# A change to a kernel

A Trainium2 kernel in Tile. Each change is traced through the code before it is run; then its result is given, and at the end why.

## The inputs

From the reference program:

~~~python
D_MODEL = 1024
BATCH = 1
SEQ = 256
DEPTH = 2
M_HEADS = 4
M_HEAD_DIM = 256
M_WIDTH = M_HEADS * M_HEAD_DIM
M_CHUNK = 128
CONV_WIDTH = 5
ATT_SLOTS = 8
ATT_HEAD_DIM = 64
ATT_PATTERNS = ((128, 1), (512, 4), (2048, 16))
N_PATTERNS = 3
ATT_HEADS = ATT_SLOTS * N_PATTERNS
ATT_WIDTH = ATT_HEADS * ATT_HEAD_DIM
ATT_OUT = ATT_SLOTS * ATT_HEAD_DIM
D_FF = -(-8 * D_MODEL // (3 * 256)) * 256
DN_ALPHA = (2 * DEPTH) ** 0.25
DN_BETA = (8 * DEPTH) ** -0.25
LN_EPS = 1e-5
NEG = -1e30
IN_SECTIONS = (2 * M_WIDTH, M_WIDTH, M_WIDTH, 4 * M_HEADS, 3 * ATT_WIDTH, 2 * D_MODEL)
N_IN = sum(IN_SECTIONS)
CTX_LEN = 256
GRID_W = 64
N_MIXERS = 4
MLP_HIDDEN = 4 * D_MODEL
N_MOD = 6
NORM_EPS = 1e-6
NEG_INF = -1e30
ATTN_HEADS = 16
ATTN_KV_HEADS = 4
ATTN_GROUP = ATTN_HEADS // ATTN_KV_HEADS
HEAD_DIM = D_MODEL // ATTN_HEADS
WINDOW = 128
ATTN_BLOCK = 128
ROPE_BASE = 10000.0
ROPE_AXIS_DIM = HEAD_DIM // 2
ROPE_FREQS = ROPE_AXIS_DIM // 2
GLA_HEADS = 4
GLA_VAL_DIM = D_MODEL
def setup_inputs(seed=0):
    out = dict(first_inputs(seed))
    for name, value in second_inputs(seed + 1).items():
        if name != "x":
            out[name + "_2"] = value
    return out
def setup_inputs(seed=0):
    import zlib
    import numpy as np
    out = dict(_drawn_inputs(seed))
    spreads = {}
    factors = {'conv_w': 5.326,
     'conv_b': 58.199,
     'gn_w': 8.0,
     'b_ada': 5.21,
     'g_pre_mix_2': 4.575,
     'g_post_mix_2': 6.206,
     'g_pre_mlp_2': 6.005,
     'g_post_mlp_2': 6.824,
     'attn_sink_2': 8.0,
     'gla_gate_bias_2': 3.632,
     'gla_g_norm_2': 40.021}
    for name, (base, spread) in spreads.items():
        noise = np.random.default_rng([zlib.crc32(name.encode()), seed]).standard_normal(out[name].shape)
        drawn = base * np.exp(spread * noise) if base else spread * noise
        out[name] = jnp.asarray(drawn.astype(out[name].dtype))
    for name, factor in factors.items():
        out[name] = (out[name] * factor).astype(out[name].dtype)
    return out
~~~

## The kernel

This version passes the check below. Parts that the changes do not touch are left out, as marked.

~~~python
import math
from contextlib import ExitStack
import numpy as np
import concourse.bass as bass
import concourse.tile as tile
from concourse import mybir
from concourse.masks import make_identity
F32 = mybir.dt.float32
F32R = mybir.dt.float32r
BF16 = mybir.dt.bfloat16
AF = mybir.ActivationFunctionType
ALU = mybir.AluOpType
# ... lines 13 to 23 left out
def plan():
    g = []
    def ws(key, w, l, c0):
        g.append((key, w, l, "ws", 0, c0))
    def nat(key, w, l, r0, c0):
        g.append((key, w, l, "nat", r0, c0))
# ... lines 30 to 33 left out
        for hf in range(2):
            for kp in range(4):
                nat(("awo", st, hf, kp), "attn_w_o_2", 0, kp * 256, hf * 512)
    def mi(q, st):
        for i in range(8):
            ws(("mi", 0, q * 8 + i, st), "w_mlp_in_2", 0, (q * 8 + i) * 128)
    def mo(q, st):
        for hf in range(2):
            for kp in range(4):
                nat(("mo", 0, q, hf, kp, st), "w_mlp_out_2", 0, q * 1024 + kp * 256, hf * 512)
    for l in range(2):
# ... lines 45 to 52 left out
        g.append((("gates", l), "w_in", l, "gates", 0, C_G))
        for qd in range(2):
            for which in range(2):
                for p in range(3):
                    for j in range(2):
                        ws(("at", l, qd, which, p, j), "w_in", l, a_col(which, p, qd * 4 + j * 2))
# ... lines 59 to 61 left out
        for h in range(4):
            for which in range(2):
                for d in range(2):
                    ws(("qk", l, h, which, d), "w_in", l, C_QK + which * 1024 + h * 256 + d * 128)
            for j in range(2 * h, 2 * h + 2):
                ws(("o", l, j), "w_in", l, C_O + j * 128)
            for kind, j in EXTRA[h]:
                if kind == "br":
                    ws(("br", l, j), "w_in", l, C_BR + j * 128)
                else:
                    g.append((("wb", l, j), "w_b", l, "wsb", 0, j * 256))
        for j in range(8):
            ws(("wa", l, j), "w_a", l, j * 128)
        for j in range(8):
            ws(("wo", l, j), "w_out", l, j * 128)
        if l == 0:
            for cb in (2, 0, 1):
                qkv(1, cb)
        else:
            mi(0, 1)
        for n, i in FF:
            if n == 1:
                ws(("w1", l, i), "w1", l, i * 128)
                ws(("w3", l, i), "w3", l, i * 128)
            else:
                g.append((("w2", l, i), "w2", l, "row", i * 128, 0))
        if l == 0:
            awo(1)
        else:
            mo(0, 1)
            mi(1, 1)
    for cb in (2, 0, 1):
        qkv(0, cb)
    mo(1, 1)
    awo(0)
    mi(2, 1)
    for q in range(3):
        mi(q, 0)
        mo(q, 0 if q < 2 else 2)
    mi(3, 2)
    for st in range(2):
        mo(3, st)
    for h in range(4):
        ws(("gq", h), "gla_w_in_2", 0, h * 128)
    for j in range(2):
        ws(("gg", j), "gla_w_in_2", 0, 2048 + j * 128)
    g.append((("gdown",), "gla_w_gate_down_2", 0, "gdown", 0, 0))
    for h in range(4):
        ws(("gk", h), "gla_w_in_2", 0, 512 + h * 128)
# ... lines 111 to 118 stand in the diff
    for n, i in LAST:
        if n == "mi":
            ws(("mi", 1, i), "w_mlp_in_2", 1, i * 128)
        else:
            g.append((("mo", 1, i), "w_mlp_out_2", 1, "row", i * 128, 0))
    n = len(g)
    for w in ("w_ada", "w_mod_2"):
        for l in range(2):
            for v in ADA_ORDER:
                for j in range(8):
                    g.append(((w, l, v, j), w, l, "colT", 0, v * 1024 + j * 128))
    return g, n
FF = [e for i in range(NFF - 2) for e in ((1, i), (2, i - 1)) if e[1] >= 0]
FF += [(1, NFF - 2), (1, NFF - 1)] + [(2, i) for i in range(NFF - 3, NFF)]
LAST = [e for i in range(30) for e in (("mi", i), ("mo", i - 1)) if e[1] >= 0]
LAST += [("mi", 30), ("mi", 31), ("mo", 29), ("mo", 30), ("mo", 31)]
EXTRA = ([("br", 8), ("br", 9)], [("br", j) for j in (10, 11, 12, 13)], [("br", 14), ("br", 15), ("wb", 0), ("wb", 1)],
         [("wb", 2), ("wb", 3)] + [("br", j) for j in range(8)])
ADA_ORDER = (1, 0, 2, 4, 3, 5)
PLAN, NMAIN = plan()
GIDX = {e[0]: i for i, e in enumerate(PLAN)}
def pack_weights(inp):
    out = np.empty((len(PLAN), 128, 1024), np.float32)
    for i, (key, w, l, kind, r0, c0) in enumerate(PLAN):
        W = inp[w][l]
        if kind == "ws":
            out[i] = W[:, c0:c0 + 128].reshape(8, 128, 128).transpose(1, 0, 2).reshape(128, 1024)
        elif kind == "nat":
            out[i] = W[r0:r0 + 256, c0:c0 + 512].reshape(2, 128, 512).transpose(1, 0, 2).reshape(128, 1024)
        elif kind == "wsb":
            out[i] = W[r0:r0 + 512, c0:c0 + 256].reshape(4, 128, 256).transpose(1, 0, 2).reshape(128, 1024)
        elif kind == "colT":
            out[i] = W[:, c0:c0 + 128].T
        elif kind == "row":
            out[i] = W[r0:r0 + 128, c0:c0 + 1024]
        elif kind == "gates":
# ... lines 155 to 163 left out
def cols(v):
    v = np.asarray(v, np.float32).reshape(-1)
    return v.reshape(-1, 128).T
def pack_vecs(inp):
    parts, n = [], 0
    def add(name, a):
# ... lines 170 to 172 left out
        parts.append(a)
    for l in range(2):
        add(("b_ada", l), cols(inp["b_ada"][l]))
        for nm in ("ln1_g", "ln1_b", "ln2_g", "ln2_b", "gn_w", "conv_b", "conv_w"):
            add((nm, l), cols(inp[nm][l]))
# ... lines 178 to 180 left out
    for l in range(2):
        for nm in ("b_mod_2", "g_pre_mix_2", "g_post_mix_2", "g_pre_mlp_2", "g_post_mlp_2"):
            add((nm, l), cols(inp[nm][l]))
    add("gla_gate_bias_2", cols(inp["gla_gate_bias_2"]))
    add("gla_g_norm_2", cols(inp["gla_g_norm_2"]))
# ... lines 186 to 231 left out
def host(inp):
    inp = {k: np.asarray(v) for k, v in inp.items()}
    r = {"w": pack_weights(inp), "vec": pack_vecs(inp), "x": np.ascontiguousarray(inp["x"][0][ORDER]),
         "abias": attention_bias(), "mmask": mlstm_masks(), "rope": rope_tables(), "bmask": block2_masks(),
         "c": np.ascontiguousarray(np.concatenate([cols(inp[k]) for k in ("c", "c_2", "c_ctx_2")], 1)),
# ... lines 237 to 248 left out
class Lazy:
    def __init__(self, f):
        self.f = f
    def __getitem__(self, k):
        return self.f(k)
class Costs:
    def __init__(self, engine, count):
        self._engine, self._count = engine, count
    def __getattr__(self, name):
        f = getattr(self._engine, name)
        def call(*a, **k):
            self._count(name, a, k)
            return f(*a, **k)
        return call
class Core:
    SLACK = 2600
    def __init__(self, nc):
        self._nc = nc
        self.pe = self.dve = 0.0
        self.tensor = Costs(nc.tensor, self._tensor)
        self.vector = Costs(nc.vector, self._vector)
    def __getattr__(self, name):
        return getattr(self._nc, name)
    def _tensor(self, name, a, k):
        out = a[0]
        n = math.prod(out.shape[1:])
        if name == "transpose":
            self.pe += 109
        elif a[1].dtype == F32R:
            self.pe += max(107, n / 2.4 + 2)
        else:
            self.pe += max(math.prod(a[1].shape[1:]), n) * 0.836 + 2
    def _vector(self, name, a, k):
        x = k.get("in0", k.get("in_", k.get("data1")))
        if x is None:
            x = a[0]
        self.dve = max(self.dve, self.pe - self.SLACK) + 90 + math.prod(x.shape[1:]) / 0.96
# ... lines 286 to 291 stand in the diff
        self.tc, self.nc, self.i, self.o = tc, Core(tc.nc), i, o
        nc = self.nc
        pool = lambda name, bufs, **k: ctx.enter_context(tc.tile_pool(name=name, bufs=bufs, **k))
        self.const = c = pool("const", 1)
        self.wp = pool("wp", 4)
        self.ps = pool("ps", 2, space=PSUM)
        self.p4, self.p2 = pool("p4", 1), pool("p2", 1)
        self.p = pool("p", 1)
        nc.gpsimd.memset(self.p4.tile([128, 112], F32, name="gap"), 0.0)
        self.cur = self.nload = self.nhi = self.nlo = 0
        self.raws, self.hi, self.W = {}, {}, {}
        self.bg, self.deferred = [], []
        self.filler = iter(())
        self.kv, self.on = [None, None], [None, None]
        self.mix_filler = [self.ctx_qkv, self.ctx_in]
        self.mlp_filler = [self.ctx_out, self.ctx_mlp]
        self.adaq, self.ada_left, self.adaraw = [], {}, {}
        self.room = -250
        self.hold = False
        self.vec = c.tile([128, i["vec"].shape[1]], F32, name="vec")
        self.ident = c.tile([128, 128], F32, name="ident")
        make_identity(tc.nc, self.ident)
        self.identr = c.tile([128, 128], F32R, name="identr")
        nc.vector.tensor_copy(out=self.identr, in_=self.ident)
        self.ones = c.tile([128, 1], F32, name="ones")
        nc.vector.memset(self.ones, 1.0)
        self.mhalf = c.tile([128, 16], F32, name="mhalf")
        nc.vector.memset(self.mhalf, -0.5)
        self.x = None
    def V(self, name):
        o, n = VOFF[name]
        return self.vec[:, o:o + n]
    def mmb(self):
        return self.ps.tile([128, 512], F32, tag="mm", name="mm", bufs=2)
    def aux(self):
        return self.ps.tile([128, 512], F32, tag="aux", name="aux", bufs=4)
# ... lines 328 to 345 left out
    def G(self, key):
# ... lines 347 to 351 left out
    def ahead(self, n):
        nc = self.nc
        while True:
# ... lines 355 to 372 left out
    def gran(self, key, mm, post=None):
        self.run_deferred()
        w = self.G(key)
        mm(*w)
        if post is not None:
            self.later(1, post)
        self.tick()
    def later(self, n, fn):
        self.deferred.append([n, fn])
    def run_deferred(self):
        for d in self.deferred:
            d[0] -= 1
        ready = [d for d in self.deferred if d[0] <= 0]
        self.deferred = [d for d in self.deferred if d[0] > 0]
        for d in ready:
            d[1]()
    def flush(self):
        while self.deferred:
            self.run_deferred()
    def add(self, gen, delay=0):
# ... lines 393 to 396 left out
        self.bg.append(run())
    def tick(self, main=True):
        live = []
        for g in self.bg:
            try:
                next(g)
                live.append(g)
# ... lines 404 to 406 left out
        if main:
            if self.adaq and not self.hold and self.nc.late < self.room:
                self.ada_step()
    def until(self, cond):
        n = 0
        while not cond():
            self.run_deferred()
            self.tick(False)
            n += 1
            assert n < 1000
        return n
    def drain(self):
        self.flush()
        self.until(lambda: not self.bg)
        self.flush()
    def ada_queue(self, w, l, v, j, cs, bias):
        self.adaq.append((w, l, v, j, cs, bias))
        self.ada_left[(w, l, v)] = self.ada_left.get((w, l, v), 0) + 1
    def ada_load(self, n, tile=None):
        for it in self.adaq[:n]:
# ... lines 427 to 431 left out
    def ada_step(self, ahead=3):
        nc = self.nc
        self.ada_load(ahead)
        w, l, v, j, cs, bias = self.adaq.pop(0)
        g = self.adaraw.pop((w, l, v, j))
        for c, dst in cs:
            junk = g if c is cs[-1][0] else self.p.tile([128, 1024], BF16, tag="junk", name="junk", bufs=1)
            nc.vector.tensor_tensor_reduce(out=junk, in0=g, in1=c, scale=1.0, scalar=0.0, op0=ALU.mult, op1=ALU.add,
                                           accum_out=dst[:, j:j + 1])
        self.ada_left[(w, l, v)] -= 1
        if self.ada_left[(w, l, v)] == 0 and bias is not None:
            for c, dst in cs:
                nc.vector.tensor_tensor(out=dst, in0=dst, in1=bias, op=ALU.add)
    def ada_need(self, w, l, v):
        while self.ada_left[(w, l, v)] > 0:
            self.ada_step()
# ... lines 448 to 454 left out
    def spread(self, n):
        return self.bcast_cols(self.silu[:, n * 8:n * 8 + 8], "silu")
# ... lines 457 to 467 left out
    def first_ws(self, keys, out, act, between=None):
# ... lines 469 to 473 left out
        for n, key in enumerate(keys):
            self.HI, self.LO = (a - n for a in ahead)
            self.gran(key, lambda wh, wl: (w.append((wh, wl)), part(n, range(6))))
# ... lines 477 to 498 left out
    def last_nat(self, key, act, banks, done):
        w, ahead = [], (self.HI, self.LO)
        for kp in (2, 3):
            self.HI, self.LO = (a + 2 - kp for a in ahead)
            self.gran(key(kp), lambda wh, wl: (w.append((wh, wl)), self.mm_nat(kp, act, banks, (0,))(wh, wl)))
        done(0)
        for _ in range(3):
# ... lines 506 to 569 left out
    def start(self, x):
# ... lines 571 to 585 left out
        uT, _ = self.t4x4("uT")
# ... lines 587 to 594 left out
        def operand(kp):
            js = slice(2 * kp, 2 * kp + 2)
            for _ in range(4):
                self.ada_step(0)
# ... lines 599 to 615 left out
        for kp in range(4):
            for pt in range(4):
                self.LOAD, self.HI, self.LO = (5 if pt else 4, 3, 2) if kp < 3 else normal
                if pt < 3:
                    self.gran(("va", 0, pt, kp), self.mm_nat(kp, ue, banks[pt]), self.va_out(va, pt, banks[pt]) if kp == 3 else None)
                else:
                    self.gran(("vm", 0, 0, kp), self.mm_nat(kp, ub, banks[3]), self.v1_out(v1, 0, banks[3]) if kp == 3 else None)
# ... lines 623 to 636 left out
    def v1_out(self, v1, h, banks):
        def post():
            for b in range(2):
                self.nc.scalar.activation(out=v1[b][:, h * 2:h * 2 + 2, 0:256], in_=self.pair(banks[b]), func=AF.Copy)
        return post
    def va_out(self, va, pt, banks):
        def post():
# ... lines 644 to 649 left out
        return post
    def setup(self, ah):
# ... lines 652 to 660 left out
        for _ in range(4):
# ... lines 662 to 666 left out
        for n in (1, 2):
            c.append(self.spread(n))
            yield
        m = self.mods = [self.const.tile([128, 2, 48], F32, name=f"mods{l}") for l in range(2)]
        for l in range(2):
            for v in ADA_ORDER:
                vs = slice(v * 8, v * 8 + 8)
                dst = [(c[0], m[l][:, 0, vs])]
                if l == 0 or v < 2:
                    dst.append((c[1], m[l][:, 1, vs]))
# ... lines 677 to 679 left out
        self.adaq = [e for e in self.adaq if early(e)] + [e for e in self.adaq if not early(e)]
# ... lines 681 to 703 left out
    def norm_to_u(self, src, st, cols, T, turn=False):
        nc = self.nc
        s, t, ag, ab = cols
# ... lines 707 to 724 left out
        to = natural if turn else lambda t: t
# ... lines 726 to 733 left out
        def keep():
            for n in range(4):
                for j in (2 * n, 2 * n + 1):
                    nc.scalar.activation(out=to(ah[j]), in_=half(j), func=AF.Identity, scale=ag[:, j:j + 1], bias=ab[:, j:j + 1])
                kept.append(n)
# ... lines 739 to 741 left out
        self.until(lambda: len(kept) == 4)
# ... lines 743 to 747 left out
    def layer1(self, l, uT, ah, va, v1):
# ... lines 749 to 751 left out
        if va is None:
            va = [self.t4("va", (128, 2, 512)) for _ in range(3)]
            for pt in range(3):
                banks = [self.aux(), self.aux()] if pt == 1 else [self.mmb(), self.mmb()]
                for kp in range(4):
                    self.gran(("va", l, pt, kp), self.mm_nat(kp, ue, banks), self.va_out(va, pt, banks) if kp == 3 else None)
        gt = {}
        ps = self.mmb()
        Z = self.t1("gz")
        self.gran(("gates", l), self.mm_ws(ps[:, 0:256], uT),
                  lambda ps=ps: nc.scalar.activation(out=natural(Z), in_=permuted(ps[:, 0:256]), func=AF.Identity, bias=self.V(("b_gates", l))))
        self.add(self.gates(l, Z, gt))
        ybT, ybt = self.t4x4("ybT", 4)
        ybdone = []
        for qd in range(2):
            qk = [self.t4("qk", (128, 2, 2, 256)) for _ in range(3)]
            for which in range(2):
                for pt in range(3):
                    ps = self.mmb()
                    def post(ps=ps, pt=pt, which=which, qk=qk):
                        nc.scalar.activation(out=qk[pt][:, which], in_=self.pair(ps), func=AF.Copy,
                                             scale=-0.125 if which == 0 else 1.0)
                    for j in range(2):
                        self.gran(("at", l, qd, which, pt, j), self.mm_ws(ps[:, j * 256:(j + 1) * 256], uT), post if j == 1 else None)
# ... lines 776 to 778 left out
        for h in range(made, 2):
            banks = [self.mmb(), self.mmb()]
            for kp in range(4):
                self.gran(("vm", l, h, kp), self.mm_nat(kp, ub, banks), self.v1_out(v1, h, banks) if kp == 3 else None)
# ... lines 783 to 789 left out
        for h in range(4):
            qk = self.t4("mqk", (128, 2, 2, 256))
            cdone = []
            for which in range(2):
                ps = self.mmb()
                for d in range(2):
                    self.gran(("qk", l, h, which, d), self.mm_ws(ps[:, d * 256:(d + 1) * 256], uT),
                              (lambda ps=ps, a=(l, h, which, qk, cdone): self.conv_start(ps, *a)) if d else None)
            self.add(self.head(l, h, qk, cdone, v1, gt, so, gn, yat, ydone))
            ps = self.mmb()
            def post(ps=ps, h=h):
                so[h] = self.p.tile([128, 2, 256], F32, tag="so", name="so", bufs=2)
                nc.scalar.activation(out=so[h], in_=self.pair(ps), func=AF.Tanh, scale=0.5)
            for j in range(2 * h, 2 * h + 2):
                self.gran(("o", l, j), self.mm_ws(ps[:, (j % 2) * 256:(j % 2) * 256 + 256], uT), post if j % 2 else None)
            for kind, j in EXTRA[h]:
                if l == 0 and h == 3 and (kind, j) == ("br", 6):
                    self.add(self.ctx_h())
                if kind == "br":
# ... lines 809 to 812 left out
                    def post(ps=ps, n=j // 2):
                        nc.scalar.activation(out=sg(n), in_=self.pair(ps), func=AF.Tanh, scale=0.5)
                    self.gran(("br", l, j), self.mm_ws(ps[:, (j % 2) * 256:(j % 2) * 256 + 256], uT), post if j % 2 else None)
# ... lines 816 to 818 left out
                if j == 0:
                    self.until(lambda: len(ybdone) == 2)
# ... lines 821 to 825 left out
                def post(j=j, ps=ps):
                    nc.vector.scalar_tensor_tensor(out=mb.pair[j], in0=sg(4 + j), scalar=1.0, in1=self.pair(ps), op0=ALU.add, op1=ALU.mult)
                self.gran(("wb", l, j), mm, post)
        yaT = Lazy(lambda j: yat[j // 2][:, j % 2])
        mT, mt = self.t4x4("mT")
        for j2 in range(4):
            ps = self.mmb()
            def post(j2=j2, ps=ps):
# ... lines 834 to 837 left out
            if j2 == 0:
                self.until(lambda: len(ydone) >= 3)
                self.first_ws([("wa", l, 0), ("wa", l, 1)], ps, lambda k: yaT[k], lambda: self.until(lambda: len(ydone) == 4))
                self.later(1, post)
# ... lines 842 to 844 left out
            for jj in range(2):
                self.gran(("wa", l, j2 * 2 + jj), self.mm_ws(ps[:, jj * 256:(jj + 1) * 256], yaT), post if jj == 1 else None)
        if l:
            self.flush()
# ... lines 849 to 853 left out
        cols = self.affine(l, 3, 4, (self.V(("ln1_g", l)), self.V(("ln1_b", l))))
# ... lines 855 to 865 left out
        for j in range(8):
# ... lines 867 to 869 left out
            def post(j=j, ps=ps):
# ... lines 871 to 876 left out
            elif j == 1:
                self.later(1, post)
            else:
                self.gran(("wo", l, j), self.mm_ws(out, mT), post if j % 2 else None)
# ... lines 881 to 887 left out
        self.flush()
# ... lines 889 to 892 left out
        u2, ah2 = self.norm_to_u(nat, st, cols, [self.trb, self.trb, self.aux, self.aux], l == 1)
# ... lines 894 to 899 left out
        for n, i in FF:
            if n == 1:
                ps = self.mmb()
                def post(i=i, ps=ps):
# ... lines 904 to 911 left out
                self.gran(("w1", l, i), self.mm_ws(ps[:, 0:256], u2))
                self.gran(("w3", l, i), self.mm_ws(ps[:, 256:512], u2), post)
            else:
# ... lines 915 to 924 left out
                if i == NFF - 3:
                    self.flush()
# ... lines 927 to 931 left out
                self.gran(("w2", l, i), mm)
        self.flush()
# ... lines 934 to 954 left out
        for _ in range(n):
# ... lines 956 to 1022 left out
    def attention_out(self, qd, c, ybt, ybdone):
        while c["done"] < 4:
# ... lines 1025 to 1028 left out
        ybdone.append(qd)
    def gates(self, l, Z, out):
        nc = self.nc
        yield
        gi, gf, e = (self.t2(n, (4, 2, 256)) for n in ("gi", "gf", "ge"))
        for n in range(2):
            nc.scalar.activation(out=gi[:, n], in_=Z[n * 64:n * 64 + 4], func=AF.Copy)
            nc.scalar.activation(out=gf[:, n], in_=Z[n * 64 + 32:n * 64 + 36], func=AF.Copy)
        nc.scalar.activation(out=e, in_=gf, func=AF.Abs)
        nc.scalar.activation(out=e, in_=e, func=AF.Exp, scale=-1.0)
        nc.scalar.activation(out=e, in_=e, func=AF.Ln, bias=1.0)
        yield
        nc.vector.scalar_tensor_tensor(out=gf, in0=gf, scalar=0.0, in1=e, op0=ALU.min, op1=ALU.subtract)
        B = self.t2("gB", (4, 2, 256))
        one = self.ones[0:4, 0:1].to_broadcast([4, 256])
        nc.vector.tensor_tensor_scan(out=B[:, 0], data0=one, data1=gf[:, 0], initial=0.0, op0=ALU.mult, op1=ALU.add)
        nc.vector.tensor_tensor_scan(out=B[:, 1, ::-1], data0=one, data1=gf[:, 1, ::-1], initial=0.0, op0=ALU.mult, op1=ALU.add)
        nc.vector.tensor_tensor(out=gi, in0=gi, in1=B, op=ALU.subtract)
        M = self.t2("gM", (4, 2, 256))
        nc.vector.tensor_tensor_scan(out=M[:, 0], data0=gi[:, 0], data1=gi[:, 0], initial=-3e38, op0=ALU.max, op1=ALU.max)
        nc.vector.tensor_tensor_scan(out=M[:, 1, ::-1], data0=gi[:, 1, ::-1], data1=gi[:, 1, ::-1], initial=-3e38, op0=ALU.max, op1=ALU.max)
        nc.vector.tensor_tensor(out=B, in0=B, in1=M, op=ALU.add)
        yield
        nc.scalar.activation(out=self.mst[0:4], in_=M, func=AF.Copy)
        gp = self.t2("gp", (4, 2, 256))
        nc.scalar.activation(out=gp.rearrange("p n (h g m) -> p (n h) g m", h=2, g=4), in_=gi.rearrange("p n (h m g) -> p (n h) g m", h=2, g=4), func=AF.Copy)
        nc.vector.tensor_tensor(out=M, in0=M, in1=self.mst[0:4].bitcast(F32), op=ALU.subtract)
        yield
        tr = self.trb()
        for n in range(2):
            for b in range(2):
                c = (n * 2 + b) * 4
                nc.tensor.transpose(tr[:, c:c + 4], gp[:, n, b * 128:(b + 1) * 128], self.ident[0:4, 0:4])
                nc.tensor.transpose(tr[:, 16 + c:16 + c + 4], B[:, n, b * 128:(b + 1) * 128], self.ident[0:4, 0:4])
        yield
        nc.scalar.activation(out=self.mst[32:36], in_=M, func=AF.Copy)
        gc = self.small([128, 2, 2, 4], "gc", 1)
        nc.vector.tensor_copy(out=gc.rearrange("p a b c -> p (a b c)"), in_=tr[:, 0:16])
        fl = self.small([128, 2, 2, 4], "fl", 1)
        nc.scalar.activation(out=fl.rearrange("p a b c -> p (a b c)"), in_=tr[:, 16:32], func=AF.Exp, scale=-1.0)
        out["gc"], out["fl"] = gc, fl
# ... lines 1070 to 1073 left out
    def conv(self, ps, l, h, which, qk, cdone):
# ... lines 1075 to 1099 left out
        cdone.append(which)
    def head(self, l, h, qk, cdone, v1, gt, so, gn, yat, ydone):
        nc = self.nc
        while len(cdone) < 2 or "gc" not in gt:
# ... lines 1104 to 1114 left out
        for n in range(2):
# ... lines 1116 to 1120 left out
            ds.append(ps)
        yield
        dd = []
        for n in range(2):
# ... lines 1125 to 1127 left out
            dd.append(d)
# ... lines 1129 to 1137 left out
        for tb in range(2):
            terms = (((0, 1),) if tb == 0 else ((0, 0), (1, 2)), ((0, 0), (1, 2)) if tb == 0 else ((1, 1),))
            po = []
            for n in range(2):
# ... lines 1142 to 1144 left out
                po.append(o)
# ... lines 1146 to 1174 left out
        ydone.append(h)
# ... lines 1176 to 1178 left out
    def bcast_cols(self, colv, name):
        nc = self.nc
        out = self.t4(name, (128, 1024))
        for h in range(2):
            ps = self.trb()
            for j in range(h * 4, h * 4 + 4):
                nc.tensor.transpose(ps[:, (j % 4) * 128:(j % 4 + 1) * 128], colv[:, j:j + 1].to_broadcast([128, 128]), self.ident)
            nc.scalar.activation(out=out[:, h * 512:(h + 1) * 512], in_=ps, func=AF.Copy)
        return out
    def gain_cols(self, l, gain, v, st):
        self.ada_need("w_mod_2", l, v)
        gc = self.small([128, 8], "qgc")
        self.nc.vector.tensor_tensor(out=gc, in0=self.mods[l][:, st, v * 8:v * 8 + 8], in1=self.V((gain, l)), op=ALU.mult)
        return gc
    def post_gain(self, *a):
        return self.bcast_cols(self.gain_cols(*a), "G")
# ... lines 1195 to 1199 left out
    def scales(self, l, gain, v_sh, v_sc, sts):
        nc = self.nc
        for v in (v_sc, v_sh):
            self.ada_need("w_mod_2", l, v)
        a = self.small([128, 2, 8], "qa")
        for st in sts:
            nc.vector.scalar_tensor_tensor(out=a[:, st], in0=self.mods[l][:, st, v_sc * 8:v_sc * 8 + 8], scalar=1.0, in1=self.V((gain, l)),
                                           op0=ALU.add, op1=ALU.mult)
        return a, [self.mods[l][:, st, v_sh * 8:v_sh * 8 + 8] for st in range(2)]
    def residual(self, x, y, G):
# ... lines 1210 to 1212 left out
        for h in range(2):
            while y[h] is None:
# ... lines 1215 to 1221 left out
            nc.vector.tensor_tensor(out=t[:, h * 512:(h + 1) * 512], in0=y[h], in1=G[:, h * 512:(h + 1) * 512], op=ALU.mult)
# ... lines 1223 to 1242 left out
    def to_h(self, xh, st, cols, t, out, banks, lag):
        nc = self.nc
        a, sh = cols
# ... lines 1246 to 1250 left out
        if banks:
            for b in range(2):
                while xh[b] is None:
# ... lines 1254 to 1257 left out
        while xh[0] is None or xh[1] is None:
            yield
        for _ in range(lag):
# ... lines 1261 to 1273 left out
        out.append([t[j // 2][:, j % 2] for j in range(8)])
    def next_h(self, st, x, y, G, cols, step=1, banks=None, lag=0):
        out, xh = [], [None] * 2
        if cols is not None:
            t = [self.t4("hT", (128, 2, 2, 256), F32R) for _ in range(4)]
        def block(b):
            if y is not None:
                yield from self.residual(x[b], y[b], G)
            if cols is not None:
                yield from self.normed(x[b], b, xh)
            else:
                out.append(b)
        for b in ((0, 1) if step else (1, 0)):
            self.add(block(b), b * step)
        if cols is not None:
            self.add(self.to_h(xh, st, cols, t, out, banks, lag))
        return out
    def wait(self, out, n=1):
        self.until(lambda: len(out) == n)
        return out[0]
    def grans2(self, key, mm, post=None):
        self.gran(key, mm, post)
# ... lines 1296 to 1304 left out
        for _ in range(4):
# ... lines 1306 to 1308 left out
    def ctx_h(self):
# ... lines 1310 to 1312 left out
        cols = self.scales(0, "g_pre_mix_2", 0, 1, (1,))
        for _ in range(3):
            yield
        self.hc = self.next_h(1, x, None, None, cols, lag=2)
    def qkv(self, st, cb, h, banks):
# ... lines 1318 to 1323 left out
        def post():
# ... lines 1325 to 1329 left out
        for kp in range(4):
            self.gran(("qkv", st, cb, kp), self.mm_nat(kp, act, banks), post if kp == 3 else None)
            yield True
    def ctx_qkv(self):
        h = self.wait(self.hc)
        for cb in (2, 0, 1):
            self.flush()
            yield from self.qkv(1, cb, h, [self.mmb(), self.mmb()])
        self.flush()
# ... lines 1339 to 1463 left out
    def ctx_out(self):
        oT = self.oc
        y = [self.t4("y", (128, 1024)) for _ in range(2)]
        self.yc = self.halves(y)
        yield from self.nat(lambda hf, kp: ("awo", 1, hf, kp), self.tokens(oT), self.yc, self.mmb)
    def ctx_u(self):
# ... lines 1470 to 1475 left out
        G = self.post_gain(0, "g_post_mix_2", 2, 1)
        yield
        self.uc = self.next_h(1, xc, self.yc, G, self.scales(0, "g_pre_mlp_2", 3, 4, (1,)), lag=2)
    def ctx_in(self):
# ... lines 1480 to 1482 left out
        self.flush()
    def ctx_mlp(self):
# ... lines 1485 to 1489 left out
        self.flush()
    def nat(self, key, act, y, bank, add=False):
        nc = self.nc
        for hf in range(2):
            self.flush()
            banks = [bank() for _ in y]
            def post(hf=hf, banks=banks):
# ... lines 1497 to 1501 left out
            for kp in range(4):
                self.gran(key(hf, kp), self.mm_nat(kp, act, banks), post if kp == 3 else None)
                yield True
        self.flush()
    def mlp_in(self, g, st, u, hid):
        for i in range(8):
            if i % 2 == 0:
                t = self.t4("hid", (128, 2, 2, 256), F32R)
            hid.append(t[:, i % 2])
            ps = self.mmb()
            self.gran(("mi", 0, g * 8 + i, st), self.mm_ws(ps[:, 0:256], u), lambda t=hid[i], ps=ps[:, 0:256]: self.relu2(ps, t))
# ... lines 1513 to 1517 left out
    def o_out(self, st, j2, oT, bank):
# ... lines 1519 to 1526 left out
        t = self.t4("oT", (128, 2, 2, 256), F32R)
        nc.scalar.activation(out=t[:, :, 0], in_=self.pair(tr), func=AF.Copy)
        nc.vector.tensor_tensor(out=t[:, :, 1], in0=self.pair(tr), in1=t[:, :, 0].bitcast(F32), op=ALU.subtract)
        oT[2 * j2], oT[2 * j2 + 1] = t[:, 0], t[:, 1]
    def layer2_attention(self, x, xc):
        nc = self.nc
        cols = self.scales(0, "g_pre_mix_2", 0, 1, (0,))
        h = self.next_h(0, x, None, None, cols, lag=2)
        while not h:
# ... lines 1536 to 1543 left out
        self.flush()
        self.on[0] = [self.tv("on", (128, 1024)) for _ in range(2)]
        oT = [None] * 8
        pools = (self.aux,) * 4 + (self.trb,)
        left = [(0, b, hq) for hq in range(16) for b in range(2)]
        for n, u in enumerate(left):
            self.add(self.unit(pools[n % len(pools)], *u), n)
            if n % 8 == 7:
                self.add(self.o_out(0, n // 8, oT, self.trb), n + 7)
        other = self.mlp_out(1, 1, self.hid_c, self.yc, self.mmb)
        n = 0
        while self.bg:
# ... lines 1556 to 1560 left out
            if self.adaq and self.nc.late < self.room:
                self.ada_step()
        self.rest(other)
        gc = self.gain_cols(0, "g_post_mix_2", 2, 0)
        cols = self.scales(0, "g_pre_mlp_2", 3, 4, (0,))
        yl = [[None] * 2 for _ in range(2)]
        for hf in range(2):
            banks = [self.aux(), self.aux()]
            for kp in range(4):
                self.gran(("awo", 0, hf, kp), self.mm_nat(kp, self.tokens(oT), banks))
                if hf == 0 and kp == 1:
                    G = self.bcast_cols(gc, "G")
            for b in range(2):
                yl[b][hf] = banks[b]
        ul = self.next_h(0, x, yl, G, cols, lag=2)
        uc = self.uc
        hc = []
        for _ in self.mlp_in(2, 1, uc, hc):
# ... lines 1579 to 1583 left out
        for g in range(3):
# ... lines 1585 to 1588 left out
            else:
                self.flush()
# ... lines 1591 to 1593 left out
        for i in range(8):
            t = self.t4("hid", (128, 2, 512), F32R)
            hid.append(t[:, :, 0:256])
            hc.append(t[:, :, 256:512])
            ps = self.mmb()
            self.gran(("mi", 0, 24 + i, 2), self.mm_ws2(ps, [ul, uc]), lambda t=t, ps=ps: self.relu2(ps, t))
        del ul, uc
        self.uc = None
        G = [self.post_gain(0, "g_post_mlp_2", 5, st) for st in range(2)]
        cols = self.scales(1, "g_pre_mix_2", 0, 1, (0, 1))
        self.rest(self.mlp_out(3, 0, hid, yl, self.aux))
        self.h1 = [self.next_h(0, x, yl, G[0], cols, lag=2), None]
        for _ in self.mlp_out(3, 1, hc, self.yc, self.aux):
            self.tick(False)
        self.h1[1] = self.next_h(1, xc, self.yc, G[1], cols, lag=2)
        self.h1[0] = self.wait(self.h1[0])
    def rest(self, gen):
        for _ in gen:
# ... lines 1612 to 1621 left out
    def layer2_gla(self, x, xc):
# ... lines 1623 to 1627 left out
        for hd in range(4):
# ... lines 1629 to 1632 left out
        def gates(j0, j1, gran):
            for j in range(j0, j1):
                if j % 2 == 0:
                    bank[0] = self.mmb()
                ps = bank[0]
                def post(j=j, ps=ps):
                    th = self.t2("gth", (128, 2, 256))
                    nc.scalar.activation(out=th, in_=self.pair(ps), func=AF.Tanh, scale=0.5)
                    nc.vector.scalar_tensor_tensor(out=og.pair[j // 2], in0=th, scalar=1.0, in1=self.pair(ps), op0=ALU.add, op1=ALU.mult)
                gran(("gg", j), self.mm_ws(ps[:, (j % 2) * 256:(j % 2) * 256 + 256], hl), post if j % 2 else None)
        gates(0, 2, self.grans2)
# ... lines 1644 to 1647 left out
        nc.sync.dma_start(out=reset.rearrange("p a b -> p (a b)"), in_=self.i["bmask"][:, 768:1792])
        tm = self.t2("tm")
        nc.sync.dma_start(out=tm, in_=self.i["bmask"][:, 256:768])
        tri = self.p.tile([128, 512], mybir.dt.int32, tag="keep", name="tri", bufs=3)
        nc.vector.tensor_copy(out=tri, in_=tm)
        wup = self.t4("wup", (64, 512))
        for d in range(2):
            nc.sync.dma_start(out=wup[d * 32:d * 32 + 16], in_=self.i["wup"][d])
        am2 = self.t4("ATm", (128, 2, 4, 128))
        nc.gpsimd.memset(am2, 0.0)
        gb = self.V("gla_gate_bias_2")
        lg, ee, ldone = [None] * 4, [None] * 4, []
        ps = self.mmb()
        dT = self.t2("dT")
        self.gran(("gdown",), self.mm_ws2(ps, h), lambda ps=ps: nc.scalar.activation(out=dT, in_=ps, func=AF.Copy))
        def decay():
            yield
            yield
            for hd in range(4):
                lg[hd] = self.t4("lg", (128, 2, 512))
                ee[hd] = self.t4("ee", (128, 2, 512))
                zs = []
                for d in range(2):
                    z = self.aux()
                    nc.tensor.matmul(z, wup[d * 32:d * 32 + 16, hd * 128:(hd + 1) * 128], dT[d * 32:d * 32 + 16], start=True, stop=True)
                    zs.append(z)
                yield
                for d in range(2):
                    b = gb[:, d * 4 + hd:d * 4 + hd + 1]
                    nc.scalar.activation(out=ee[hd][:, d], in_=zs[d], func=AF.Abs, bias=b)
                    nc.vector.tensor_scalar(out=lg[hd][:, d], in0=zs[d], scalar1=b, scalar2=0.0, op0=ALU.add, op1=ALU.min)
                nc.scalar.activation(out=ee[hd], in_=ee[hd], func=AF.Exp, scale=-1.0)
            yield
            for hd in range(4):
                nc.scalar.activation(out=ee[hd], in_=ee[hd], func=AF.Ln, bias=1.0)
            yield
# ... lines 1684 to 1712 stand in the diff
            t16 = self.small([128, 1], "gt16", 4)
            nc.vector.tensor_scalar(out=t16, in0=tot, scalar1=i16, scalar2=None, op0=ALU.mult)
            ke = self.t2("ke")
            nc.vector.tensor_tensor(out=ke[:, 0:256].rearrange("p (c t) -> p c t", c=4), in0=last.unsqueeze(2).to_broadcast([128, 4, 64]),
                                    in1=B[:, 0:256].rearrange("p (c t) -> p c t", c=4), op=ALU.subtract)
            yield
            dec = self.small([128, 4], "gdec", 4)
            nc.scalar.activation(out=ke[:, 256:512], in_=B[:, 256:512], func=AF.Exp, scale=-i16, bias=t16)
            nc.scalar.activation(out=ke[:, 0:256], in_=ke[:, 0:256], func=AF.Exp, scale=i16)
            nc.scalar.activation(out=dec, in_=last, func=AF.Exp, scale=i16)
            if d == 0:
                H[hd]["qk"] = self.t4("gqk", (128, 2, 2, 256))
                H[hd]["kn"] = self.t4("gkn", (128, 2, 4, 128))
            qq, ki = H[hd]["qk"][:, d, 0], H[hd]["qk"][:, d, 1]
            nc.scalar.activation(out=qq, in_=B[:, 0:256], func=AF.Exp, scale=i16)
            nc.scalar.activation(out=ki, in_=B[:, 0:256], func=AF.Exp, scale=-i16)
            yield
            nc.vector.tensor_tensor(out=ke, in0=ke, in1=k, op=ALU.mult)
            nc.vector.tensor_tensor(out=qq, in0=qq, in1=qT[:, hd], op=ALU.mult)
            nc.vector.tensor_tensor(out=ki, in0=ki, in1=k[:, 0:256], op=ALU.mult)
            yield
            tr = self.trb()
            for b in range(4):
                nc.tensor.transpose(tr[:, b * 128:(b + 1) * 128], ke[:, b * 128:(b + 1) * 128], self.ident)
            if H[hd]["at"] is None:
                H[hd]["at"] = self.aux()
            for b in range(2):
                bs = slice(b * 128, b * 128 + 128)
                nc.tensor.matmul(H[hd]["at"][:, (d * 2 + b) * 128:(d * 2 + b + 1) * 128], ki[:, bs], qq[:, bs], start=True, stop=True)
            yield
# ... lines 1743 to 1748 stand in the diff
            s4 = self.t4("gS", (128, 4, 256))
            states = {}
            yield
            nc.scalar.activation(out=s4[:, 0], in_=st[:, 0:256], func=AF.Copy)
            states[order[d][0]] = s4[:, 0]
            for n in range(3):
                c = order[d][n]
                rows = slice((c % 2) * 64, (c % 2) * 64 + 64)
                st = self.aux()
                nc.tensor.matmul(st[:, 0:256], kn[rows, c // 2], v[hd][rows, c // 2], start=True, stop=True)
                yield
                nc.vector.scalar_tensor_tensor(out=s4[:, n + 1], in0=states[c], scalar=dec[:, c:c + 1], in1=st[:, 0:256], op0=ALU.mult, op1=ALU.add)
                states[order[d][n + 1]] = s4[:, n + 1]
            H[hd]["S"][d] = states
            H[hd]["qd"][d] = qq
            H[hd]["done"] += 1
        def outputs(hd):
            while H[hd]["done"] < 2:
                yield
            am = am2[:, hd % 2]
            nc.vector.copy_predicated(am.rearrange("p a b -> p (a b)"), tri, H[hd]["at"])
            yield
            o = self.aux()
            for b in range(2):
                oc = o[:, b * 256:(b + 1) * 256]
                for d in range(2):
                    nc.tensor.matmul(oc, am[:, d * 2 + b], v[hd][:, b], start=d == 0, stop=False)
                for hf in range(2):
                    c = b * 2 + hf
                    for d in range(2):
                        nc.tensor.matmul(oc[hf * 64:hf * 64 + 64], H[hd]["qd"][d][:, c * 64:(c + 1) * 64], H[hd]["S"][d][c], start=False, stop=d == 1)
            yield
            on = self.t2("gon", (128, 2, 256))
            for b in range(2):
                oc = o[:, b * 256:(b + 1) * 256]
                nc.vector.tensor_copy(out=on[:, b], in_=oc)
                jk = self.t1("gsq")
                nc.scalar.activation(out=jk, in_=oc, func=AF.Square, accum_out=ss[:, b, hd:hd + 1])
            yield
            rs = self.rstd_of(ss[:, :, hd], 1e-6, 2, 1.0 / 256)
            yield
            for b in range(2):
                nc.vector.tensor_scalar(out=on[:, b], in0=on[:, b], scalar1=rs[:, b:b + 1], scalar2=None, op0=ALU.mult)
            yield
            tr = self.trb()
            for jj in range(2):
# ... lines 1795 to 1800 stand in the diff
            nc.vector.tensor_tensor(out=o32, in0=o32, in1=og.pair[hd], op=ALU.mult)
            yield
            t = self.t4("goT", (128, 2, 2, 256), F32R)
            self.split(t[:, :, 0], t[:, :, 1], o32)
            ot[hd] = t
        gn = self.small([128, 2], "ggn", 1)
        nc.vector.tensor_scalar(out=gn, in0=self.V("gla_g_norm_2"), scalar1=0.5, scalar2=None, op0=ALU.mult)
        ot = [None] * 4
        steps = lambda n: [self.tick(False) for _ in range(n)]
        def head(hd, delay):
            for d in range(2):
                self.add(direction(hd, d), delay + d * 2)
            self.add(outputs(hd), delay + 2)
        def values(hd):
            v[hd] = self.t4("gv", (128, 4, 256)) if hd == 3 else self.wp.tile([128, 4, 256], F32, tag="araw", name="gv", bufs=3)
            self.flush()
            banks = [self.mmb(), self.mmb()]
            def mm(hf):
                def f(wh, wl):
                    for n in range(4):
                        out = banks[n // 2][:, (n % 2) * 256:(n % 2) * 256 + 256]
                        for kk in range(4):
                            k = hf * 4 + kk
                            a = lambda p: h[n // 2][k][:, p, (n % 2) * 128:(n % 2) * 128 + 128]
                            w = slice(kk * 256, kk * 256 + 256)
                            nc.tensor.matmul(out, a(0), wh[:, w], start=k == 0 and n % 2 == 0, stop=False)
                            nc.tensor.matmul(out, a(1), wh[:, w], start=False, stop=False)
                            nc.tensor.matmul(out, a(0), wl[:, w], start=False, stop=k == 7 and n % 2 == 1)
                        if hf and n % 2:
                            nc.scalar.activation(out=v[hd][:, n - 1:n + 1], in_=self.pair(banks[n // 2]), func=AF.Copy)
# ... lines 1831 to 1856 stand in the diff
            if hf == 1:
                self.drain()
            bk = [bank() for _ in range(2)]
            if hf == 1:
                u = self.next_h(0, x, y, G, cols, step=0, banks=(self.trb, self.trb, self.aux, self.aux))
            for kp in range(4 - 2 * hf):
                self.until(lambda: ot[kp] is not None)
                self.gran(("gwo", hf, kp), self.mm_nat(kp, act(oT), bk))
                steps(2 * (1 - hf))
            done = lambda b: y[b].__setitem__(hf, bk[b])
            if hf == 1:
                self.last_nat(lambda kp: ("gwo", hf, kp), act(oT), bk, done)
            else:
                done(0)
                done(1)
        u = self.wait(u)
        hid = [None] * 32
        acc = [[self.aux() for _ in range(2)] for _ in range(2)]
        def products(i, b, wh, wl, halves=(0, 1)):
            bs = slice(b * 128, b * 128 + 128)
            for hf in halves:
                w = slice(hf * 512, hf * 512 + 512)
                t = hid[i]
                nc.tensor.matmul(acc[b][hf], t[:, 0, bs], wh[:, w], start=i == 0, stop=False)
                nc.tensor.matmul(acc[b][hf], t[:, 1, bs], wh[:, w], start=False, stop=False)
                nc.tensor.matmul(acc[b][hf], t[:, 0, bs], wl[:, w], start=False, stop=i == 31)
        last = []
        for n, i in LAST:
            if n == "mi":
                ps = self.mmb()
                hid[i] = self.t2("hid", (128, 2, 256), F32R)
                self.gran((n, 1, i), self.mm_ws(ps[:, 0:256], u), lambda i=i, ps=ps: self.relu2(ps[:, 0:256], hid[i]))
                if i == 4:
                    G = self.post_gain(1, "g_post_mlp_2", 5, 0)
                continue
            if i == 29:
                self.flush()
            def mm(wh, wl, i=i):
                for b in range(2 if i < 30 else 1):
                    products(i, b, wh, wl)
                if i >= 30:
                    last.append((i, 1, wh, wl))
            self.gran((n, 1, i), mm)
        ends = [self.finish(x[b], acc[b], G, self.o["out"][b * 128:(b + 1) * 128]) for b in range(2)]
        next(ends[0])
        next(ends[0])
        for hf in range(2):
# ... lines 1904 to 1909 left out
    def finish(self, x, y, G, out):
# ... lines 1911 to 1914 left out
        for h in range(2):
# ... lines 1916 to 1921 left out
            nc.vector.tensor_tensor(out=t[:, c[h]], in0=y[h], in1=G[:, c[h]], op=ALU.mult)
# ... lines 1923 to 1942 left out
~~~

## The check

Each version is built for the chip and then run in the instruction-level simulator with its race detector on. The run must end, and the outputs must be finite and agree with the reference within bounds. A version can fail by a data race, a semaphore race, a deadlock, NaN or inf, wrong values, a read of memory that it has not written, or a refusal by the build. The simulator fills memory that was never written with NaN and refuses most reads of bytes that still belong to an earlier tile. Tile gives a tile its slot at its first write; tiles of one tag take their slots in the order in which the code first writes them, while other ready work may be reordered; a deadlock over slots is found when the kernel is built. The race detector takes semaphore waits and drains, with what follows from them, as order. Queue order serves between TensorE's matmuls and transposes, except in the row-tile case below; on another engine it does not order a compute instruction's write after an earlier compute instruction's read, whatever the distance. It also counts as data races, when nothing orders them, two engines on one PSUM bank and 32-partition quadrant, reads included; two matmuls from different row tiles of one tiling mode into one bank and quadrant; and two Pool instructions in which different Q7 cores both read or both write the same 16 partitions, the cores being counted from each operand's start partition. A wait on an engine's compute instruction covers its earlier compute instructions. Most reads of SBUF or PSUM bytes last written under another tensor's name are refused, padding included.

## Change 1, to the kernel above

~~~diff
--- before.py
+++ after.py
@@ -111,8 +111,8 @@
     for h in range(4):
         for hf in range(2):
             g.append((("gv", h, hf), "gla_w_in_2", 0, "wsb", hf * 512, 1024 + h * 256))
-    for j in range(2, 8):
-        ws(("gg", j), "gla_w_in_2", 0, 2048 + j * 128)
+        for j in range(2 * h, 2 * h + 2) if h else ():
+            ws(("gg", j), "gla_w_in_2", 0, 2048 + j * 128)
     for hf in range(2):
         for kp in range(4):
             nat(("gwo", hf, kp), "gla_w_o_2", 0, kp * 256, hf * 512)
@@ -286,6 +286,7 @@
     @property
     def late(self):
         return self.dve - self.pe
+DELAY = (0, 2, 0, 0)
 class Kernel:
     LOAD, HI, LO, RAWS = 5, 3, 2, 4
     def __init__(self, ctx, tc, i, o):
@@ -1684,29 +1685,33 @@
             for hd in range(4):
                 f = lg[hd].rearrange("p a b -> p (a b)")
                 nc.vector.tensor_tensor(out=f, in0=f, in1=ee[hd].rearrange("p a b -> p (a b)"), op=ALU.subtract)
-                if hd % 2:
-                    yield
-            for hd in range(4):
                 B = ee[hd]
                 nc.vector.tensor_tensor_scan(out=B[:, 0], data0=reset[:, 0], data1=lg[hd][:, 0], initial=0.0, op0=ALU.mult, op1=ALU.add)
                 nc.vector.tensor_tensor_scan(out=B[:, 1, ::-1], data0=reset[:, 1, ::-1], data1=lg[hd][:, 1, ::-1], initial=0.0,
                                              op0=ALU.mult, op1=ALU.add)
-                if hd % 2:
-                    yield
-            ldone.append(1)
+                ldone.append(hd)
+                yield
         self.add(decay())
+        while self.adaq:
+            self.ada_step()
+        gmix = self.gain_cols(1, "g_post_mix_2", 2, 0)
+        cols = self.scales(1, "g_pre_mlp_2", 3, 4, (0,))
         kT = [self.tv("gkT", (128, 2, 512)) for _ in range(2)]
         for hd in range(4):
             ps = self.mmb()
             self.gran(("gk", hd), self.mm_ws2(ps, h), lambda hd=hd, ps=ps: nc.scalar.activation(out=kT[hd // 2][:, hd % 2], in_=ps, func=AF.Copy))
             if hd:
                 self.tick(False)
-        v = [None] * 4
+            if hd == 2:
+                G = self.bcast_cols(gmix, "G")
+        v, vdone, gdone = [None] * 4, [], [0]
         ss = self.small([128, 2, 4], "gss", 1)
         i16 = 1.0 / 16
         order = (0, 1, 2, 3), (3, 2, 1, 0)
         H = [dict(S=[None, None], qd=[None, None], at=None, done=0) for _ in range(4)]
         def direction(hd, d):
+            while hd not in ldone:
+                yield
             k = kT[hd // 2][:, hd % 2]
             B = ee[hd][:, d]
             last, tot = (B[:, 63:256:64], B[:, 511:512]) if d == 0 else (B[:, 0:256:64], B[:, 256:257])
@@ -1743,6 +1748,8 @@
             kn = H[hd]["kn"][:, d]
             nc.scalar.activation(out=kn.rearrange("p a b -> p (a b)"), in_=tr, func=AF.Copy)
             yield
+            while hd not in vdone:
+                yield
             st = self.aux()
             for b in range(2):
                 nc.tensor.matmul(st[:, 0:256], kn[:, 2 + b], v[hd][:, 2 + b], start=b == 0, stop=b == 1)
@@ -1795,6 +1802,8 @@
                 for b in range(2):
                     nc.tensor.transpose(tr[:, jj * 256 + b * 128:jj * 256 + b * 128 + 128], on[:, b, jj * 128:(jj + 1) * 128], self.ident)
             yield
+            while hd not in gdone or any(f.__name__ == "post" for _, f in self.deferred):
+                yield
             o32 = self.t2("go32", (128, 2, 256))
             for jj in range(2):
                 nc.scalar.activation(out=o32[:, jj], in_=tr[:, jj * 256:(jj + 1) * 256], func=AF.Copy, scale=gn[:, jj:jj + 1])
@@ -1831,26 +1840,20 @@
                 return f
             for hf in range(2):
                 self.gran(("gv", hd, hf), mm(hf))
+                if hf:
+                    vdone.append(hd)
                 steps(2)
-        while self.adaq:
-            self.ada_step()
-        gmix = self.gain_cols(1, "g_post_mix_2", 2, 0)
-        cols = self.scales(1, "g_pre_mlp_2", 3, 4, (0,))
+        oT = Lazy(lambda k: ot[k // 2][:, k % 2])
         for hd in range(4):
-            if hd == 1:
-                self.until(lambda: ldone)
-                head(0, 1)
-            if hd == 3:
-                head(1, 1)
+            head(hd, DELAY[hd])
             values(hd)
-        self.flush()
-        head(2, 0)
-        head(3, 5)
-        oT = Lazy(lambda k: ot[k // 2][:, k % 2])
-        G = self.bcast_cols(gmix, "G")
-        for j in range(2, 8):
-            gates(j, j + 1, self.gran)
-            steps(2)
+            self.flush()
+            if hd:
+                gates(2 * hd, 2 * hd + 1, self.gran)
+                steps(2)
+                gates(2 * hd + 1, 2 * hd + 2, self.gran)
+                gdone.append(hd)
+                steps(2)
         self.flush()
         y = [[None] * 2 for _ in range(2)]
         for hf, bank in enumerate((self.mmb, self.aux)):
~~~

### Trace

1. The hunks, in the diff's order.
- `plan()`: the `("gg", j)` granules for j = 2..7 move in behind each head's `("gv", h, hf)` pair; this touches the `PLAN` order and the weight loads.
- `DELAY = (0, 2, 0, 0)`: start delays for the heads.
- `decay()`: subtract and scans are fused per head on `lg[hd]`, `ee[hd]`, and `ldone` receives `hd`. The `ada_step` loop, `gain_cols` and `scales` move ahead of the `gk` granules; `G = self.bcast_cols(gmix, "G")` moves to `hd == 2` (`trb` banks, one `t4`); `vdone` and `gdone = [0]` are new; `direction` waits on `ldone`.
- `direction`: waits on `vdone` before reading `v[hd]` and taking `st` (tag `aux`).
- `outputs`: waits on `gdone` and on deferred `post`s before reading `og.pair[hd]`.
- Main loop: `head(hd)` comes before `values(hd)`, with gates interleaved; touches tags `araw` (3 slots), `mm` (2), `aux` (4), `trb`.

2. Does the plan order match the use order? Plan: gv 0,0; gv 0,1; gv 1,0; gv 1,1; gg 2, 3; gv 2,*; gg 4, 5; gv 3,*; gg 6, 7. The loop issues `values(0)`, `values(1)`, `gates(2,3)`, `gates(3,4)`, `values(2)`, and ends with `gates(7,8)`. The sequences are identical.

3. Is `ee[hd]` read as B before its scans? `direction` spins on `while hd not in ldone`, and `ldone.append(hd)` follows both scans. In `decay`, each subtract reads `ee[hd]` before the scan overwrites it, and all four Ln calls come earlier. `decay` has 2 + 4 + 2 + 4 yields. The gk loop gives 4 granule ticks plus 3 `tick(False)`, 7 in all, so head 0's scans fall inside `values(0)`. The spin covers that.

4. Is `kT` written before `ke * k`? The post of `("gk", 3)` is deferred by one. `values(0)` calls `self.flush()` before its first granule, and `head(0, 0)` only queues generators. All four `kT` copies therefore precede the first read.

5. Is `v[hd]` complete when read? The copies `out=v[hd][:, n - 1:n + 1]` are issued inside `mm(1)` at n = 1 and n = 3; `vdone.append(hd)` follows that granule. `outputs` reads `v[hd][:, b]` only after `done == 2`, which lies behind the `vdone` spin.

6. Is `og.pair[hd]` written before `outputs` multiplies by it? For hd = 1, `gates(3, 4)` defers `post` by one and `gdone.append(1)` follows at once. The second clause, `any(f.__name__ == "post" ...)`, holds the reader until the next `flush` or `gran` has run it. For hd = 0, `gates(0, 2, ...)` ran earlier and its post has run by the next `gran`. For hd = 3, the `self.flush()` after the loop runs it. Later, `until` calls `run_deferred` on each trip, so the spin ends.

7. Can the `mm` tag wedge? `values(hd)` takes both slots and its copies are issued inside `mm(1)`. `gates` takes one bank at even j; its post is run by the `flush` in the next `values`, ahead of `banks = [self.mmb(), self.mmb()]`. Every reader is issued before the next writer.

8. Tag `araw` has 3 slots, shared by `v[0..2]` and possibly by the `ada_load` tiles, whose lines are left out. The `while self.adaq` loop still ends before `values(0)`, and `v[3]` is a `t4`. Three tiles fit three slots.

9. Tag `aux` has 4 slots; does the denser overlap exceed them in issue order? Count ticks t from the first granule of `values(0)`. `values` gives 6 ticks, and a pair of gates gives 6 more. Then `values(0)` is t1-6, `values(1)` t7-12, gates t13-18, `values(2)` t19-24, gates t25-30, `values(3)` t31-36. The body of `add` is left out, so delays are taken as one tick each, with an error of about one.

10. Head 0. After 7 ticks `decay` has one or two steps left before head 0's scans, so `ldone` has 0 by about t3. Direction 0 then passes three yields and writes `at0` near t7, `kn` at t8, and `st` from t9. Each `st` is read one tick after its matmul, so a direction holds one or two for about five ticks. Direction 1 runs at most two ticks behind. `done` reaches 2 near t15, `at0` is read by `copy_predicated`, and `o0` lives for the next two ticks.

11. Head 1 starts at t7 + 2 = t9 and t11. `at1` is written near t12, and `st` starts near t14 (`vdone` has 1 from t10). Around t14-16 the live tiles are `at0`, `at1`, an `st` of head 0 and up to two of head 1. That is near the count of 4, but an overshoot wedges if the writer's slot is freed by an instruction that depends on it. Tiles of a tag are first written in code order, while other ready work may be reordered. The reader of an older `st` depends only on older `st` tiles, `dec` and `s4`. The release of `at0` needs `copy_predicated`, which depends on `at0`, `tri` and `am2`. With only `at0` and `at1` long-lived, two slots keep turning. Heads 2 and 3 start 12 ticks apart (t19, t31), which is looser.

12. `am2[:, hd % 2]` is shared by heads 0 and 2. Head 0's matmuls read it near t16; head 2 rewrites it near t30, so the write follows the read in code order on one tile, which Tile tracks.

13. Tag `trb`. `bcast_cols` at `hd == 2` writes each bank and copies it out at once. In `outputs`, `tr` is now held across the new spin. For head 0 the spin lasts only while a gate post is deferred, two ticks at most. Head 1 reaches it near t26, and a post is deferred over t28-30; the only other `trb` users then are head 2's transposes near t22-24, already read. The slot count of `trb` is in lines left out. The reader of the held `tr` needs the gate post, which of the PSUM tags needs `mm` only, so no cycle shows there.

14. Do `G`, `gmix` and `cols` survive their longer lives? `G` is now a `t4` held from the gk loop to `next_h`, beside `lg`, `ee`, `wup`, `am2`. All of `lg` and `ee` are live when it is written. The definitions of `t4`, `t2` and `small` are left out, so neither the slot count nor the SBUF total can be formed. Between the new place and the old one, no printed line takes another `"qgc"`, `"qa"` or `"G"` tile. `gain_cols` and `scales` each call `ada_need` before reading `mods`.

15. The PSUM groups are unchanged: `at` quarters use `start=True, stop=True` each, and `st` opens with `start=b == 0`. The removed `until(lambda: ldone)` is replaced by the spin of step 3, and the removed `flush` by the one behind each `values(hd)`.

16. Weighing. No printed line shows a read before its write or an unordered pair. The open risks are a slot deadlock or lack of space from the earlier `G` and the overlap of steps 11 and 13; the pool sizes for `G` and step 13 are unseen. The riskiest new access is the read of `og.pair[hd]`, closed by the `gdone` and deferred-`post` spin. The forecast is a pass, with a slot deadlock the next most likely outcome.

Verdict before the run: it passes the check (chance of passing: 66 in 100).

### Result

The version passed the check.

## Why change 1 passed

A near version read memory that it had not written, or went out of bounds:

~~~text
RuntimeError: Attempt to read data for sbuf tensor og_20031 (id: 2953) accessed memory that's potentially conflicting with
  - xh_19878 (line 337, 
~~~

From that version to this one:

~~~diff
--- before.py
+++ after.py
@@ -112,6 +112,6 @@
         for hf in range(2):
             g.append((("gv", h, hf), "gla_w_in_2", 0, "wsb", hf * 512, 1024 + h * 256))
-    for j in range(2, 8):
-        ws(("gg", j), "gla_w_in_2", 0, 2048 + j * 128)
+        for j in range(2 * h, 2 * h + 2) if h else ():
+            ws(("gg", j), "gla_w_in_2", 0, 2048 + j * 128)
     for hf in range(2):
         for kp in range(4):
@@ -287,4 +287,5 @@
     def late(self):
         return self.dve - self.pe
+DELAY = (0, 2, 0, 0)
 class Kernel:
     LOAD, HI, LO, RAWS = 5, 3, 2, 4
@@ -1704,5 +1705,5 @@
             if hd == 2:
                 G = self.bcast_cols(gmix, "G")
-        v, vdone = [None] * 4, []
+        v, vdone, gdone = [None] * 4, [], [0]
         ss = self.small([128, 2, 4], "gss", 1)
         i16 = 1.0 / 16
@@ -1802,4 +1803,6 @@
                     nc.tensor.transpose(tr[:, jj * 256 + b * 128:jj * 256 + b * 128 + 128], on[:, b, jj * 128:(jj + 1) * 128], self.ident)
             yield
+            while hd not in gdone or any(f.__name__ == "post" for _, f in self.deferred):
+                yield
             o32 = self.t2("go32", (128, 2, 256))
             for jj in range(2):
@@ -1843,12 +1846,13 @@
         oT = Lazy(lambda k: ot[k // 2][:, k % 2])
         for hd in range(4):
-            if hd < 3:
-                head(hd, (0, 4, 4)[hd])
+            head(hd, DELAY[hd])
             values(hd)
-        self.flush()
-        head(3, 4)
-        for j in range(2, 8):
-            gates(j, j + 1, self.gran)
-            steps(2)
+            self.flush()
+            if hd:
+                gates(2 * hd, 2 * hd + 1, self.gran)
+                steps(2)
+                gates(2 * hd + 1, 2 * hd + 2, self.gran)
+                gdone.append(hd)
+                steps(2)
         self.flush()
         y = [[None] * 2 for _ in range(2)]
~~~

The weakest place was the last multiply of `outputs`, `nc.vector.tensor_tensor(out=o32, in0=o32, in1=og.pair[hd], op=ALU.mult)`. Its operand is written by the deferred `post` of `gates`, through `out=og.pair[j // 2]`.

In the near version, heads 1 and 2 were started inside the `values` loop, while `gates(j, j + 1, self.gran)` for j = 2..7 ran only after it, and nothing held the reader. A head reached the multiply before its pair was written, likely head 1; the message names no head. It names an `og` tensor read over bytes that may conflict with `xh`.

The rule is the check's, and the message matches it: most reads of bytes still belonging to an earlier tile are refused. A read issued ahead of its write in the code has no writer to wait for.

For heads 1 to 3 this version runs the gates of pair `hd` right after `values(hd)`, and it holds the reader with `while hd not in gdone or any(f.__name__ == "post" for _, f in self.deferred)`. `gran` only queues `post` with `self.later(1, post)`, so `gdone.append(hd)` comes before the write is issued; the second clause covers that gap. A version with the spin alone or the reordering alone was not run, and the chip was not run.

The trace in hindsight. Step 6 bears on it: the gates of pair `hd` now run right after `values(hd)`, which puts each `og.pair[hd]` write ahead of its read, and `gdone` plus the deferred-`post` clause would hold a reader that came earlier. Step 11 is false in "`vdone` has 1 from t10": `values(1)` ticks t7, t8-9, then t10 inside the second `gran`, and `vdone.append(hd)` follows that tick, so generators first see it at t11. Step 10 counts head 0 late, even with delays taken as in step 9: `decay` appends 0 to `ldone` at t2, so `at0` is written at t5, the first `st` at t7, and `done` reaches 2 near t12, not t15. So step 11's list of live tiles for t14-16 is false too, since `at0` and head 0's `st` tiles have been read by then, and step 12's t16 should be near t13. Step 13's "two ticks at most" should be three, as its own t28-30 shows. Step 14 is false in "All of `lg` and `ee` are live when it is written": `decay` has taken five steps when `G` is written, and these fill the tiles of heads 0 and 1 only. Steps 9 to 11 guessed the delay in the left-out `add`; steps 6 (`grans2`), 8, 13 and 14 rested on left-out lines. The pass settles, for the build and simulator, the doubts over slot deadlock on `aux`, `trb` and `araw`, and over space for the earlier `G`.

To carry over. When a generator is started earlier in a tick-driven kernel, list every tile it reads and confirm that each write is issued before the read in code order. Where the write sits in a deferred `post`, check that the gating flag also waits for that `post` to run.
